# A change to a kernel

A Trainium2 kernel in Tile for eight cores. Each change is traced through the code before it is run; then its result is given, and at the end why.

## The inputs

From the reference program:

~~~python
D_MODEL = 2048
BATCH = 1
SEQ = 256
DEPTH = 2
ROPE_THETA = 10000.0
LN_EPS = 1e-5
RET_HEADS = 4
RET_HEAD_DIM = 256
RET_WIDTH = RET_HEADS * RET_HEAD_DIM
RET_CHUNK = 128
CONV_CHANNELS = D_MODEL - RET_WIDTH
CONV_TAPS = 31
EVEN_IN = 4 * RET_WIDTH + 2 * CONV_CHANNELS
DSA_HEADS = 16
DSA_HEAD_DIM = D_MODEL // DSA_HEADS
DSA_KV_HEADS = 4
IDX_HEADS = 16
IDX_DIM = 64
TOPK_MAX = 256
QUERY_BLOCK = 128
ODD_IN = DSA_HEADS * DSA_HEAD_DIM + 2 * DSA_KV_HEADS * DSA_HEAD_DIM + IDX_HEADS * IDX_DIM + IDX_DIM + IDX_HEADS
N_EXPERTS = 16
N_GROUPS = 4
EXPERTS_PER_GROUP = N_EXPERTS // N_GROUPS
TOP_K = 2
EXPERT_FF = 512
N_EVEN = (DEPTH + 1) // 2
N_ODD = DEPTH // 2
DEEPNORM_ALPHA = (2 * DEPTH) ** 0.25
DEEPNORM_BETA = (8 * DEPTH) ** -0.25
kernel_name = 'hybrid_retention_conformer_dsa_moe'
f32 = jnp.float32
_drawn_inputs = setup_float32
def setup_float32(seed: int = 0) -> dict:
    key = jax.random.key(0)
    ks = jax.random.split(key, 18)
    def nrm(k, shape, scale):
        return jax.random.normal(k, shape, f32) * scale
    return {
        'x': nrm(ks[0], (BATCH, SEQ, D_MODEL), 1.0),
        'even_w_in': nrm(ks[1], (N_EVEN, D_MODEL, EVEN_IN), D_MODEL ** -0.5),
        'even_ret_gn_g': 1.0 + nrm(ks[2], (N_EVEN, RET_WIDTH), 0.02),
        'even_conv_w': nrm(ks[3], (N_EVEN, CONV_TAPS, CONV_CHANNELS), CONV_TAPS ** -0.5),
        'even_conv_b': nrm(ks[4], (N_EVEN, CONV_CHANNELS), 0.02),
        'even_conv_ln_g': 1.0 + nrm(ks[5], (N_EVEN, CONV_CHANNELS), 0.02),
        'even_conv_ln_b': nrm(ks[6], (N_EVEN, CONV_CHANNELS), 0.02),
        'even_w_out': nrm(ks[7], (N_EVEN, D_MODEL, D_MODEL), D_MODEL ** -0.5 * DEEPNORM_BETA),
        'odd_w_in': nrm(ks[8], (N_ODD, D_MODEL, ODD_IN), D_MODEL ** -0.5),
        'odd_w_out': nrm(ks[9], (N_ODD, DSA_HEADS * DSA_HEAD_DIM, D_MODEL), (DSA_HEADS * DSA_HEAD_DIM) ** -0.5 * DEEPNORM_BETA),
        'mix_ln_g': 1.0 + nrm(ks[10], (DEPTH, D_MODEL), 0.02),
        'mix_ln_b': nrm(ks[11], (DEPTH, D_MODEL), 0.02),
        'moe_w_gu': nrm(ks[12], (DEPTH, N_EXPERTS, D_MODEL, 2 * EXPERT_FF), D_MODEL ** -0.5),
        'moe_w_down': nrm(ks[13], (DEPTH, N_EXPERTS, EXPERT_FF, D_MODEL), EXPERT_FF ** -0.5 * DEEPNORM_BETA),
        'ffn_ln_g': 1.0 + nrm(ks[14], (DEPTH, D_MODEL), 0.02),
        'ffn_ln_b': nrm(ks[15], (DEPTH, D_MODEL), 0.02),
        'router_w': nrm(ks[16], (D_MODEL, N_EXPERTS), D_MODEL ** -0.5),
        'router_b': nrm(ks[17], (N_EXPERTS,), 0.01),
    }
def setup_float32(seed=0):
    import zlib
    import numpy as np
    out = dict(_drawn_inputs(seed))
    spreads = {}
    factors = {'even_ret_gn_g': 4.18,
     'even_conv_ln_b': 2.804,
     'even_conv_b': 3.498,
     'even_conv_ln_g': 3.01}
    for name, (base, spread) in spreads.items():
        noise = np.random.default_rng([zlib.crc32(name.encode()), seed]).standard_normal(out[name].shape)
        drawn = base * np.exp(spread * noise) if base else spread * noise
        out[name] = __import__('jax').numpy.asarray(drawn.astype(out[name].dtype))
    for name, factor in factors.items():
        out[name] = (out[name] * factor).astype(out[name].dtype)
    return out
def setup_inputs():
    return {k: jnp.asarray(v).astype(jnp.bfloat16) for k, v in setup_float32(0).items()}
~~~

## The kernel

This version passes the check below. Parts that the changes do not touch are left out, as marked.

~~~python
import numpy as np
import ml_dtypes
import concourse.bass as bass
from concourse import mybir
from concourse.replica_groups import get_cc_xor_peer_info
BF = mybir.dt.bfloat16
F32 = mybir.dt.float32
F16 = mybir.dt.float16
ALU = mybir.AluOpType
ACT = mybir.ActivationFunctionType
AX = mybir.AxisListType
ALPHA = 4.0 ** 0.25
EPS = 1e-5
GROUPS = [list(range(8))]
NEG = -1e30
def input_shard_spec():
    return {
        "even_w_in": (None, "hbm", None),
        "moe_w_gu": (None, ("core_a", "core_b", "hbm"), None, None),
        "moe_w_down": (None, ("core_a", "core_b", "hbm"), None, None),
        "odd_w_out": (None, ("core_a", "core_b", "hbm"), None),
    }
def _tables():
# ... lines 24 to 27 left out
    for R in range(8):
# ... lines 29 to 32 left out
    def rot(n):
        m = np.zeros((n, n), f32)
        for d in range(n // 2):
            m[d + n // 2, d] = -1.0
            m[d, d + n // 2] = 1.0
        return m
# ... lines 39 to 50 left out
    def cs(half):
        inv = (10000.0 ** (-np.arange(half, dtype=np.float64) / half)).astype(f32)
        ang = pos[:, None] * inv[None, :]
        return np.cos(ang.astype(np.float64)).T.astype(f32), np.sin(ang.astype(np.float64)).T.astype(f32)
    t["rope"] = np.concatenate(cs(128), 1).astype(np.float16)
    t["rope64"] = np.concatenate([np.tile(m, (2, 1)) for m in cs(64)], 1).astype(f32)
    t["rope32"] = np.concatenate([np.tile(m, (4, 1)) for m in cs(32)], 1).astype(f32)
    blk = ((i[:, None] % 16 == i[None, :] % 16) & (i[:, None] // 64 == i[None, :] // 64)) / 2048.0
    t["tf"] = np.concatenate([blk, np.tile(np.arange(64)[None] - 1000.0, (128, 1))], 1).astype(f32)
# ... lines 60 to 69 left out
    for r in range(8):
        for hh in range(2):
            selh[r, 64 + 2 * r + hh, hh] = 1.0
        for a in range(2):
            for p in range(16):
                T = a * 128 + r * 16 + p
# ... lines 76 to 79 left out
def kernel(tc, ins, outs):
    from contextlib import ExitStack
    with ExitStack() as es:
        es.enter_context(tc.manual_schedule())
        _body(tc, ins, outs, es)
def _body(tc, ins, outs, es):
# ... lines 86 to 89 left out
    T = {k: nc.inline_tensor(v, name="tb_" + k) for k, v in _tables().items()}
    cp = es.enter_context(tc.sbuf_pool(name="const", bufs=1))
    wp = es.enter_context(tc.sbuf_pool(name="wts", bufs=13))
    ap_ = es.enter_context(tc.sbuf_pool(name="acts", bufs=1))
    sp = es.enter_context(tc.sbuf_pool(name="small", bufs=2))
    pp = es.enter_context(tc.psum_pool(name="ps", bufs=8))
    p0_open = ExitStack()
    p0 = p0_open.enter_context(tc.sbuf_pool(name="phase0", bufs=1))
    V, S, G, PE = nc.vector, nc.scalar, nc.gpsimd, nc.tensor
# ... lines 99 to 101 left out
    def btile(pool, *args, **kw):
        if not branch:
            return pool.tile(*args, **kw)
        k = kw["name"] + kw.pop("key", "")
        if k not in kept:
            kept[k] = pool.tile(*args, **kw)
        return kept[k]
    def psum(shape, dt=F32):
        if rotation and dt == F32:
            t = rotation.pop(0)
            rotation.append(t)
            v = t[:, 0:int(np.prod(shape[1:]))]
            return v.rearrange("p (a b) -> p a b", a=shape[1]) if len(shape) == 3 else v
        return pp.tile(shape, dt, name="ps", tag="ps")
    flip = [0]
    def evac(o, i):
        flip[0] ^= 1
        if flip[0]:
            V.tensor_copy(o, i)
        else:
            S.copy(o, i)
    def warm(n, rhs):
        ps = psum([128, 512])
        for i in range(n):
            PE.matmul(ps[:], lhsT=ident, rhs=rhs, start=True, stop=True)
    ld = nc.sync.dma_start
    gld = nc.gpsimd.dma_start
    ident_t = cp.tile([128, 128], BF, name="ident")
    ld(out=ident_t[:], in_=T["id"][:])
    ident = ident_t[:]
    rope0 = p0.tile([128, 512], F16, name="rope0")
    nc.scalar.dma_start(out=rope0[:], in_=T["rope"][:])
    rcos, rsin = rope0[:, 0:256], rope0[:, 256:512]
    tb = cp.tile([128, 320], BF, name="tb")
# ... lines 136 to 139 left out
    tf = cp.tile([128, 192], F32, name="tf")
    nc.scalar.dma_start(out=tf[:], in_=T["tf"][:])
    blk, iota = tf[:, 0:128], tf[:, 128:192]
    pid = nc.sync.partition_id()
    head = pid // 2
    xt = ap_.tile([128, 2, 1024], BF, name="xt", tag="htok")
    for a in range(2):
        for i in range(2):
            ld(out=xt[:, a, i * 512:(i + 1) * 512], in_=x[a * 128:(a + 1) * 128, bass.ds((pid % 2) * 1024 + i * 512, 512)])
    pids = nc.scalar.partition_id()
    pidv = nc.vector.partition_id()
    pidg = nc.gpsimd.partition_id()
    def rowb(nm, src, n=128):
        t = p0.tile([128, n], BF, name="rb_" + nm)
        gld(out=t[:], in_=src.broadcast_to([128, n]))
        return t
    cw = p0.tile([31, 128], BF, name="cw")
    gld(out=cw[:], in_=ins["even_conv_w"][0][:, bass.ds(pidg * 128, 128)])
    cb = p0.tile([1, 128], BF, name="cb")
# ... lines 159 to 163 left out
    def wld(out, in_):
        stream.append((out, in_))
    def pump(n=10 ** 6):
        for o_, i_ in stream[:n]:
            ld(out=o_, in_=i_)
        del stream[:n]
    def hold(ap):
        t = sp.tile([1, 4], ap.dtype, name="hold")
        ld(out=t[:], in_=ap)
    def wseg(src, offs, n, kk=0):
        t = wp.tile([128, 16, 256], BF, name="ring", tag="ring")
        kk = 512 // n
        for c, off in enumerate(offs):
            sl = slice(off, off + n) if isinstance(off, int) else bass.ds(off, n)
            for i in range(0, 16, kk):
                wld(out=t[:, i:i + kk, c * n:(c + 1) * n], in_=src[:, i:i + kk, sl])
        return t
    def wrows(srcs):
        t = wp.tile([128, 2, 2048], BF, name="ring", tag="ring")
        for i, sr in enumerate(srcs):
            for c in range(4):
                wld(out=t[:, i, c * 512:(c + 1) * 512], in_=sr[:, c * 512:(c + 1) * 512])
        return t
    def whalf(src, offs):
        t = wp.tile([128, 16, 256], BF, name="ring", tag="ring")
        for c, off in enumerate(offs):
            for i, j in ((0, 2), (2, 4), (4, 6), (6, 8)):
                wld(out=t[:, c * 8 + i:c * 8 + j, :], in_=src[:, i:j, bass.ds(off, 256)])
        return t[:].rearrange("p (c k) f -> p c k f", c=2)
# ... lines 193 to 198 left out
    dec = p0.tile([128, 386], F16, name="dec")
    selh = cp.tile([128, 2], F32, name="selh")
    wo = ins["even_w_out"][0]
    w_o0 = wrows([wo[bass.ds(pid * 128 + 1024, 128), :], wo[bass.ds(pid * 128, 128), :]])
    pump()
    xrow = ap_.tile([96, 2048], BF, name="xrow", tag="m_y")
    rb = cp.tile([32, 16], BF, name="rb")
    def act_loads():
        sld = nc.scalar.dma_start
        for a in range(2):
            sld(out=xrow[(a + 1) * 32:(a + 1) * 32 + 16, :], in_=x[bass.ds(pids * 16 + a * 128, 16), :])
        sld(out=dec[:], in_=T["dec"][:].rearrange("r p q -> p r q")[:, bass.ds(pids, 1)].rearrange("p o q -> p (o q)"))
        sld(out=xrow[0:16, :].rearrange("c (p e) -> c p e", e=16), in_=ins["router_w"].rearrange("(c p) e -> c p e", p=128))
        sld(out=rb[:], in_=ins["router_b"][:].unsqueeze(0).broadcast_to([32, 16]))
    def moe_weights(l):
        W = [[{}, []] for e in range(2)]
# ... lines 215 to 219 left out
        for e in range(2):
            for c in range(2):
                W[e][1].append(wp.tile([128, 2, 2048], BF, name="ring", tag="ring"))
# ... lines 223 to 228 left out
    PUMP = [34, 18, 3, 41, 4, 10, 17, 27, 22, 13, 3, 99]
    pump(PUMP.pop(0))
    ones = cp.tile([128, 128], BF, name="ones")
    G.memset(ones[:], 1.0)
    mhalf = cp.tile([128, 2], F32, name="mhalf")
    G.memset(mhalf[:], -0.5)
    u = ap_.tile([128, 286], F16, name="u")
    G.memset(u[:, 0:30], 0.0)
    ident16 = cp.tile([128, 128], F16, name="ident16")
    V.tensor_copy(ident16[:], ident)
    identf = cp.tile([128, 128], F32, name="identf")
    V.tensor_copy(identf[:], ident)
    selr = cp.tile([128, 32], F32, name="selr")
    V.tensor_copy(selr[:].rearrange("p (a t) -> p a t", a=2), ident.rearrange("p (a x) -> p a x", a=2)[:, :, 0:16])
    nident = cp.tile([128, 128], BF, name="nident")
    V.tensor_scalar(nident[:], ident, NEG, None, ALU.mult)
    alphaI = cp.tile([128, 128], F32, name="alphaI")
    V.tensor_scalar(alphaI[:], ident, ALPHA, None, ALU.mult)
    def rstd_of(var_ap, n, eps):
        P = var_ap.shape[0]
        r = sp.tile([128, 2], F32, name="rsr")
        src = var_ap
        if eps is not None:
            v = sp.tile([128, 2], F32, name="rsv")
            V.tensor_scalar(v[:P, :n], var_ap, eps, None, ALU.add)
            src = v[:P, :n]
        G.tensor_tensor(r[:P, :n], src, mhalf[:P, :n], ALU.pow)
        return r
    def silu2(o, h_ap, shape, other=None):
        n = int(np.prod(shape[1:]))
        t = btile(sp, [128, 512], F32, name="sg", tag="s2")
        tv = t[:shape[0], :n]
        S.activation(tv, h_ap, ACT.Tanh, scale=0.5)
        if other is None:
            V.scalar_tensor_tensor(o, tv, 1.0, h_ap, ALU.add, ALU.mult)
        else:
            V.scalar_tensor_tensor(tv, tv, 1.0, h_ap, ALU.add, ALU.mult)
            V.scalar_tensor_tensor(o, tv, 0.5, other, ALU.mult, ALU.mult)
    xT = ap_.tile([128, 8, 256], BF, name="xT", tag="xT")
# ... lines 268 to 275 left out
    cwT = p0.tile([128, 31], F32, name="cwT")
    V.tensor_copy(cwT[:], cwf_ps[:])
    diag = ap_.tile([128, 32, 128], BF, name="diag", tag="parth")
    for t in range(31):
        if t % 3:
            V.tensor_scalar(diag[:, t, :], ident, cwT[:, t:t + 1], None, ALU.mult)
        else:
            S.activation(diag[:, t, :], ident, ACT.Copy, scale=cwT[:, t:t + 1])
    odd_v, opp_s = pidv % 2, 1 - pids % 2
    rxs = ap_.tile([128, 2304], F16, name="rxs", tag="recv")
    swaps = {k: (p0.tile([128, n], F16, name="tx_" + k), rxs[:, i * 512:i * 512 + n])
             for i, (k, n) in enumerate((("ab", 512), ("q", 512), ("k", 512), ("v", 512), ("g", 256)))}
    cst_r = p0.tile([128, 8, 12], F32, name="cstr")
    pair_es = ExitStack()
    cc = pair_es.enter_context(tc.collective(replica_groups=GROUPS, shared_outs=[rxs[:], cst_r[:]], sems=6))
    pair_sem = dict(zip(swaps, cc.sems))
    def swap(k):
        for arm in tc.SwitchCoreId([mybir.EngineType.Pool], n=128):
            to = get_cc_xor_peer_info(arm.logical, 1)
            assert to.peer_dma_mask == 0xFFFF
            cc.remote_dma(swaps[k][1], swaps[k][0][:], remote_sem=pair_sem[k], pid=to.peer_pid, routing_id=to.peer_routing_id, dma_engine_mask=to.peer_dma_mask)
    def swapped(k):
        cc.wait_inc(pair_sem[k], 16, acquire=[swaps[k][1]])
        return swaps[k][1]
    def projT(w, seg):
        ps = psum([128, 2, 256])
        for c in range(2):
            for k in range(8):
                PE.matmul(ps[:, c, :], lhsT=w[:, seg, k, c * 128:(c + 1) * 128], rhs=xT[:, k, :], start=c == 0 and k == 0, stop=c == 1 and k == 7)
        return ps
    def projN(w, seg):
        ps = psum([128, 2, 256])
        for a in range(2):
            for k in range(8):
                PE.matmul(ps[:, a, :], lhsT=xT[:, k, a * 128:(a + 1) * 128], rhs=w[:, seg, k, :], start=a == 0 and k == 0, stop=a == 1 and k == 7)
        return ps
    def flat(ps):
        return ps[:].rearrange("p a b -> p (a b)")
    gnh = p0.tile([128, 128], F32, name="gnh")
# ... lines 315 to 325 left out
    sg = sp.tile([128, 512], F32, name="sg", tag="s2")
    gab = sp.tile([128, 512], F32, name="gab", tag="s2")
# ... lines 328 to 337 left out
    def rope_feat(part_, k, nm):
        ps = p0.tile([128, 2, 256], F32, name="qk", bufs=2)
        V.tensor_tensor(flat(ps), flat(part_), swaps[k][1], ALU.add)
        o = p0.tile([128, 2, 256], F16, name=nm)
        t = [sp.tile([128, 256], F32, name="rt", tag="s1", bufs=4) for _ in range(4)]
        V.tensor_tensor(t[0][:], ps[:, 0, :], rcos, ALU.mult)
        V.tensor_tensor(t[3][:], ps[:, 0, :], rsin, ALU.mult)
        V.tensor_tensor(t[1][:], ps[:, 1, :], rsin, ALU.mult)
        V.tensor_tensor(t[2][:], ps[:, 1, :], rcos, ALU.mult)
        V.tensor_tensor(o[:, 0, :], t[0][:], t[1][:], ALU.subtract)
        V.tensor_tensor(o[:, 1, :], t[2][:], t[3][:], ALU.add)
        return o
    ps_cv = [psum([128, 128]) for a in range(2)]
    cstat = p0.tile([128, 2, 6], F32, name="cstat")
    cy = p0.tile([128, 2, 128], F32, name="cy")
# ... lines 353 to 360 left out
    for a in range(2):
        S.copy(cy[:, a], ps_cv[a][:])
    inc = cc.remote_dma_broadcast_einops(cst_r[:], cstat[:].rearrange("p a s -> p (a s)"), remote_sem=cc.sems[5], repeat="R p f -> S p R f")
    cc.wait_inc(cc.sems[5], inc, acquire=[cst_r[:]])
    ps_v = projN(w_vg, 0)
    S.copy(swaps["v"][0][:], flat(ps_v))
    swap("v")
    swapped("v")
    PT = p0.tile([128, 2, 256], F16, name="PT")
# ... lines 370 to 377 left out
    mixT = p0.tile([128, 2, 256], F16, name="mixT")
    cmv = p0.tile([128, 2, 2], F32, name="cmv")
    cst_v = cst_r[:].rearrange("p r (a s) -> p a r s", a=2)
    cst_c = p0.tile([128, 2, 48], F32, name="cstc")
# ... lines 382 to 389 left out
    vs = p0.tile([128, 2, 256], F16, name="vs")
# ... lines 391 to 397 left out
    xo = ap_.tile([128, 512], F32, name="xo")
# ... lines 399 to 407 left out
    zc = sp.tile([128, 2, 128], F32, name="cz", tag="s1", bufs=4)
# ... lines 409 to 412 left out
    zt = sp.tile([128, 256], F32, name="zt", tag="s1", bufs=4)
    zf = zc[:].rearrange("p a d -> p (a d)")
    S.activation(zt[:], zf, ACT.Tanh, scale=0.5)
    mv = p0.tile([128, 2, 2], F32, name="rmv")
    st = p0.tile([128, 2, 6], F32, name="rst")
# ... lines 418 to 422 left out
    gs_ = sp.tile([128, 2, 128], F32, name="gs", tag="s1", bufs=4)
    V.tensor_tensor(gs_[:], ps_g[:, :, bass.ds(odd_v * 128, 128)], swaps["g"][1].rearrange("p (a f) -> p a f", a=2), ALU.add)
    gf = gs_[:].rearrange("p a d -> p (a d)")
    gt_ = sp.tile([128, 256], F32, name="gt", tag="s1", bufs=4)
    S.activation(gt_[:], gf, ACT.Tanh, scale=0.5)
    cvo = p0.tile([128, 2, 128], F16, name="cvo")
# ... lines 429 to 433 left out
    lnr = ap_.tile([4, 8, 512], BF, name="lnr", tag="xT")
# ... lines 435 to 437 left out
    sgg = p0.tile([128, 2, 128], F32, name="sgg")
# ... lines 439 to 442 left out
    ro = p0.tile([128, 2, 128], F16, name="ro")
    yn = sp.tile([128, 2, 128], F32, name="ryn", tag="s1", bufs=4)
# ... lines 445 to 448 left out
    def alloc_part(nm):
        t = ap_.tile([128, 2, 2, 1024], F16, name=nm, tag="parth")
        return [t[:, nh] for nh in range(2)]
    def out_tile(lhs, ws, part, nh, a, n, ps=None, i0=0, add=False):
        ps = psum([128, 512]) if ps is None else ps
        c0 = nh * 1024 + n * 512
        o = part[nh][:, a, n * 512:(n + 1) * 512]
        if add == "any":
            add = not flip[0]
            flip[0] ^= add
            if not add:
                PE.matmul(ps[:], lhsT=ident16[:], rhs=o, start=True, stop=False)
                i0 = -1
        for i in range(max(i0, 0), len(ws)):
            PE.matmul(ps[:], lhsT=lhs[i][:, a * 128:(a + 1) * 128], rhs=ws[i][:, c0:c0 + 512], start=i == 0 and i0 == 0, stop=i == len(ws) - 1)
        if add:
            V.tensor_tensor(o, o, ps[:], ALU.add)
        else:
            evac(o, ps[:])
    def out_proj(lhs, ws, part, nh, add=False):
        for a in range(2):
            for n in range(2):
                out_tile(lhs, ws, part, nh, a, n, add=add)
    def resid(res):
        pss = [psum([128, 256]) for _ in range(2)]
        for f in range(2):
            PE.matmul(pss[f][:], lhsT=alphaI[:], rhs=res[:, f * 256:(f + 1) * 256], start=True, stop=False)
        return pss
    def a2a_ln(part, ps, l, i, nm, dt=F16, hb_first=False, enter=None):
        rt = ap_.tile([128, 2, 2, 1024], F16, name="recv", tag="recv")
        recv = [rt[:, nh] for nh in range(2)]
        cuts = (2, 2) if i == 0 and l == 1 else (1, 1)
        wds = [1024 // c for c in cuts]
        pieces = [(nh, slice(n * wds[nh], n * wds[nh] + wds[nh])) for nh in range(2) for n in range(cuts[nh])]
        with tc.collective(replica_groups=GROUPS, shared_outs=[recv[nh][:, :, s] for nh, s in pieces], sems=len(pieces)) as cc:
            for sem, (nh, s) in zip(cc.sems, pieces):
                inc = cc.remote_dma_broadcast_einops(recv[nh][:, :, s], part[nh][:, :, s], remote_sem=sem, rearrange="R (S p) a f -> S (R p) a f", sizes={"S": 8})
            if stream:
                hold(part[1][0:1, 1, 512:516])
                pump(PUMP.pop(0))
            for sem, (nh, s) in zip(cc.sems, pieces):
                cc.wait_inc(sem, inc, acquire=[recv[nh][:, :, s]])
        if enter is not None:
            enter()
        for nh in range(2):
            for b in range(2):
                for f in range(2):
                    for a in range(2):
                        g = a * 2 + nh
                        c0 = b * 512 + f * 256
                        PE.matmul(ps[f][g * 32:(g + 1) * 32, :], lhsT=sel[:, b, :], rhs=recv[nh][:, a, c0:c0 + 256], start=False, stop=b == 1, tile_position=(0, g * 32))
            if i == l == 0:
                warm(nh, recv[nh][:, 0, 0:512])
            elif i == 0 or dt != BF and nh:
                warm(2 if nh else 3, recv[nh][:, 0, 0:512])
        mv = sp.tile([128, 2, 2], F32, name="lmv")
        sq = sp.tile([128, 512], F32, name="sq", tag="s2")
        S.activation(sq[:, 0:256], ps[0][:], ACT.Square, accum_out=mv[:, 0, 1:2])
        V.reduce_sum(mv[:, 1, 0:1], ps[1][:], axis=AX.X)
        S.activation(sq[:, 256:512], ps[1][:], ACT.Square, accum_out=mv[:, 1, 1:2])
        V.reduce_sum(mv[:, 0, 0:1], ps[0][:], axis=AX.X)
        p2 = psum([128, 2, 2])
        PE.matmul(p2[:].rearrange("p a b -> p (a b)"), lhsT=blk, rhs=mv[:].rearrange("p a b -> p (a b)"), start=True, stop=True)
        if dt != BF:
            warm(3 if l else 6, recv[1][:, 0, 0:512])
        mm = sp.tile([128, 2], F32, name="lmm")
        V.reduce_sum(mm[:], p2[:].rearrange("p f k -> p k f"), axis=AX.X)
        ms = sp.tile([128, 1], F32, name="lms")
        V.tensor_tensor(ms[:], mm[:, 0:1], mm[:, 0:1], ALU.mult)
        v = sp.tile([128, 1], F32, name="lv")
        V.scalar_tensor_tensor(v[:], mm[:, 1:2], EPS, ms[:], ALU.add, ALU.subtract)
        r = rstd_of(v[:], 1, None)
        hp = sp.tile([128, 512], F32, name="hp", tag="s2")
        for f in range(2):
            sl = slice(f * 256, f * 256 + 256)
            V.scalar_tensor_tensor(hp[:, sl], ps[f][:], mm[:, 0:1], lt[i][:, l, sl], ALU.subtract, ALU.mult)
        hb = sp.tile([128, 512], dt, name="hb", tag="s3", bufs=3)
        if dt == BF:
            for f in range(2):
                sl = slice(f * 256, f * 256 + 256)
                V.scalar_tensor_tensor(hb[:, sl], hp[:, sl], r[:, 0:1], lt[i][:, 2 + l, sl], ALU.mult, ALU.add)
            return None, hb
        if l == 1:
            hb_first = True
        h = ap_.tile([128, 512], F32, name=nm)
        if hb_first:
            for f in range(2):
                sl = slice(f * 256, f * 256 + 256)
                V.scalar_tensor_tensor(hb[:, sl], hp[:, sl], r[:, 0:1], lt[i][:, 2 + l, sl], ALU.mult, ALU.add)
        def full():
            V.scalar_tensor_tensor(h[:], hp[:], r[:, 0:1], lt[i][:, 2 + l], ALU.mult, ALU.add)
            return h
        if l == 1:
            return (hp, r, full), hb
        full()
        if not hb_first:
            S.copy(hb[:], h[:])
        return h, hb
    GATHER = dict(repeat="R (a j p) f -> S (R p) a j f", sizes={"j": 4, "a": 2})
    nxt = {}
    def opener(outs_of, sems):
        def enter():
            stack = ExitStack()
            tiles = outs_of()
            cc = stack.enter_context(tc.collective(replica_groups=GROUPS, shared_outs=[t[:] for t in tiles], sems=sems))
            nxt["x"] = (stack, cc, *tiles)
        return enter
    open_gather = opener(lambda: (ap_.tile([128, 2, 4, 512], F16, name="ht", tag="htok"), ap_.tile([128, 2, 2], F32, name="gater", tag="gater")), 2)
    open_hT = opener(lambda: (ap_.tile([128, 2, 8, 256], F16, name="hT", tag="htok"),), 2)
    open_out = opener(lambda: (ap_.tile([128, 2, 4, 512], BF, name="hout", tag="htok"),), 4)
    def gather_route(h, hb, l):
        stack, cc, ht, gr = nxt.pop("x")
        with stack:
            inc = cc.remote_dma_broadcast_einops(ht[:], hb[:], remote_sem=cc.sems[0], **GATHER)
            hold(hb[0:1, 508:512])
            pump(PUMP.pop(0))
            gate, ps_r = route(h, hb, l)
            hold(gate[0:1, 0:4])
            pump(PUMP.pop(0))
            inc2 = cc.remote_dma_broadcast_einops(gr[:], gate[:], remote_sem=cc.sems[1], rearrange="R (a p) (S e) -> S (R p) a e", sizes={"S": 8, "a": 2})
            cc.wait_inc(cc.sems[1], inc2, acquire=[gr[:]])
            cc.wait_inc(cc.sems[0], inc, acquire=[ht[:]])
        return ht, gr, ps_r
    def logits(h, evs, then=None):
        hT_ = sp.tile([128, 4, 128], F32, name="rhT", tag="s2")
        hv = hT_[:].rearrange("p c (j a t) -> p a c j t", j=4, a=2)
        for q in range(2):
            pt = psum([128, 256])
            for c in range(2):
                PE.transpose(pt[:, c * 128:(c + 1) * 128], h[:, (q * 2 + c) * 128:(q * 2 + c + 1) * 128], identf[:])
            pv = pt[:].rearrange("p (c a j t) -> p a c j t", c=2, a=2, j=4)
            for a in range(2):
                evs[q * 2 + a](hv[:, a, q * 2:q * 2 + 2], pv[:, a])
        if then:
            then()
        lg = psum([32, 16])
        n = 0
        for c in range(4):
            for j in range(4):
                PE.matmul(lg[:], lhsT=hT_[:, c, j * 32:(j + 1) * 32], rhs=rwf[:, j * 4 + c, :], start=n == 0, stop=n == 15)
                n += 1
        return lg
    def route(h, hb, l):
        if l:
            hp, r, full = h
            p32 = psum([32, 1])
            r32 = sp.tile([32, 1], F32, name="r32")
            def rows():
                PE.matmul(p32[:], lhsT=selr[:], rhs=r[:, 0:1], start=True, stop=True)
                S.copy(r32[:], p32[:])
            raw = logits(hp, [S.copy, S.copy, S.copy, V.tensor_copy], rows)
            warm(13, hb[:])
            lg = sp.tile([32, 16], F32, name="lgn")
            V.scalar_tensor_tensor(lg[:], raw[:], r32[:, 0:1], betalg[:], ALU.mult, ALU.add)
        else:
            lg = logits(h, [S.copy, S.copy, V.tensor_copy, V.tensor_copy])
            ps_r = resid(h)
        th = sp.tile([32, 16], F32, name="th")
        S.activation(th[:], lg[:], ACT.Tanh, scale=0.5)
        if l == 0:
            S.copy(betalg[:], logits(betaf, [S.copy] * 4)[:])
        sl = sp.tile([32, 4, 4], F32, name="sl")
        V.scalar_tensor_tensor(sl[:].rearrange("p g y -> p (g y)"), th[:], 0.5, rbh[:], ALU.mult, ALU.add)
        aff = sp.tile([32, 4, 4], F32, name="aff")
        V.tensor_scalar(aff[:].rearrange("p g y -> p (g y)"), th[:], 0.5, 0.5, ALU.mult, ALU.add)
        gt = sp.tile([32, 4, 4, 4], F32, name="r_gt")
        V.tensor_tensor(gt[:], sl[:].unsqueeze(2).broadcast_to([32, 4, 4, 4]), sl[:].unsqueeze(3).broadcast_to([32, 4, 4, 4]), ALU.is_gt)
        cnt = sp.tile([32, 4, 4], F32, name="r_cnt")
        V.reduce_sum(cnt[:].rearrange("p g y -> p (g y)"), gt[:].rearrange("p g y z -> p (g y) z"), axis=AX.X)
        t2 = sp.tile([32, 4, 4], F32, name="r_t2")
        V.scalar_tensor_tensor(t2[:], cnt[:], 1.5, sl[:], ALU.is_lt, ALU.mult)
        ta = sp.tile([32, 4, 4], F32, name="r_ta")
        V.scalar_tensor_tensor(ta[:], cnt[:], 1.5, aff[:], ALU.is_lt, ALU.mult)
        gs = sp.tile([32, 4], F32, name="r_gs")
        V.reduce_sum(gs[:], t2[:], axis=AX.X)
        gm = sp.tile([32, 1], F32, name="r_gm")
        V.reduce_max(gm[:], gs[:], axis=AX.X)
        mk = sp.tile([32, 4, 4], F32, name="r_mk")
        ws = sp.tile([32, 1], F32, name="r_ws")
        V.scalar_tensor_tensor(mk[:], gs[:].unsqueeze(2).broadcast_to([32, 4, 4]), gm[:, 0:1], ta[:], ALU.is_ge, ALU.mult, accum_out=ws[:])
        wr = sp.tile([32, 1], F32, name="r_wr")
        V.reciprocal(wr[:], ws[:])
        gate = sp.tile([32, 16], F32, name="r_gate")
# ... lines 632 to 635 left out
    def moe(ht, gr, W, part, pieces):
        m = sp.tile([128, 2, 2], BF, name="m_m")
        V.tensor_scalar(m[:], gr[:], 0.0, None, ALU.is_gt)
        pps = psum([128, 2, 2])
        PE.matmul(pps[:, 0, :], lhsT=tri, rhs=m[:, 0, :], start=True, stop=True)
        PE.matmul(pps[:, 1, :], lhsT=ones[:], rhs=m[:, 0, :], start=True, stop=False)
        PE.matmul(pps[:, 1, :], lhsT=tri, rhs=m[:, 1, :], start=False, stop=True)
        pos = sp.tile([128, 4], F32, name="m_pos")
        V.scalar_tensor_tensor(pos[:], m[:].rearrange("p a e -> p (a e)"), -1000.0, pps[:].rearrange("p a e -> p (a e)"), ALU.mult, ALU.add)
        pcn = psum([128, 2])
        for a in range(2):
            PE.matmul(pcn[:], lhsT=ones[:], rhs=m[:, a, :], start=a == 0, stop=a == 1)
        engines = (mybir.EngineType.PE, mybir.EngineType.Activation, mybir.EngineType.DVE)
        cf = sp.tile([1, 1], F32, name="m_cf")
        ci = sp.tile([1, 1], mybir.dt.int32, name="m_ci")
        def overflow_flag():
            V.reduce_max(cf[:], pcn[0:1, :], axis=AX.X)
            V.tensor_scalar(ci[:], cf[:], 64.0, None, ALU.is_gt)
        def overflow():
            branch.append(True)
            acts2 = [sp.tile([128, 4, 64], F16, name=f"m_actf{e}", bufs=1) for e in range(2)]
            for base in (64, 128, 192):
                _, GT2 = moe_in(ht, gr, pos, base, xg=xg)
                moe_up(xg, W, acts2)
                moe_down(acts2, GT2, W, part, True)
            branch.clear()
            kept.clear()
        xg, GT = moe_in(ht, gr, pos, 0, overflow_flag)
        acts = [sp.tile([128, 4, 64], F16, name=f"m_act{e}", bufs=1) for e in range(2)]
        moe_up(xg, W, acts)
        moe_down(acts, GT, W, part, False)
        pump(pieces)
        over = nc.values_load(ci[:], engines=engines, min_val=0, max_val=1)
        with tc.If(over > 0, preferred_fallthrough_block=False):
            rotation.extend(pp.tile([128, 512], F32, name="ps", tag="ps") for i in range(5))
            overflow()
            if pieces == 0:
                warm(30, ht[:, 0, 0, :])
            rotation.clear()
    def moe_in(ht, gr, pos, base, then=None, xg=None):
# ... lines 676 to 679 left out
        P = btile(sp, [128, 2, 2, 64], BF, name="m_P")
        Pf = P[:].rearrange("p a e s -> p (a e) s")
        V.tensor_tensor(Pf, iota.unsqueeze(1).broadcast_to([128, 4, 64]), pos[:].unsqueeze(2).broadcast_to([128, 4, 64]), ALU.is_equal)
        if then is not None:
            then()
            warm(2, ht[:, 0, 0, :])
        Pg = btile(sp, [128, 2, 128], F16, name="m_Pg")
        V.tensor_tensor(Pg[:].rearrange("p a (e s) -> p (a e) s", e=2), Pf, gr[:].rearrange("p a e -> p (a e)").unsqueeze(2).broadcast_to([128, 4, 64]), ALU.mult)
        Pa = P[:].rearrange("p a e s -> p a (e s)")
        if xg is None:
            xg = ap_.tile([128, 16, 128], F16, name="m_xg", tag="xT")
        hv = ht[:].rearrange("p a j f -> p a (j f)")
        for c4 in range(4):
            ps = psum([128, 4, 128])
# ... lines 694 to 697 left out
        GT = btile(sp, [128, 256], F16, name="m_GT")
# ... lines 699 to 703 left out
    def moe_up(xg, W, acts):
        for e in range(2):
            act = acts[e]
            gts = W[e][0]
            for hf in range(2):
                pa = psum([128, 2, 64])
                pb = psum([128, 2, 64])
                for ps, c in ((pa, hf), (pb, 2 + hf)):
                    for m2 in range(2):
                        for k in range(16):
                            PE.matmul(ps[:, m2, :], lhsT=gts[c][:, k, m2 * 128:(m2 + 1) * 128], rhs=xg[:, k, e * 64:(e + 1) * 64], start=k == 0, stop=k == 15)
                silu2(act[:, hf * 2:hf * 2 + 2, :].rearrange("p a b -> p (a b)"), pa[:].rearrange("p a b -> p (a b)"), [128, 128], other=pb[:].rearrange("p a b -> p (a b)"))
    def moe_down(acts, GT, W, part, add):
        ysb = btile(ap_, [128, 2048], F16, name="m_y", tag="m_y")
        def down(n):
            ps = psum([128, 512])
            for k in range(4):
                for e in range(2):
                    dn = W[e][1]
                    PE.matmul(ps[e * 64:(e + 1) * 64, :], lhsT=acts[e][:, k, :], rhs=dn[k // 2][:, k % 2, n * 512:(n + 1) * 512], start=k == 0, stop=k == 3, tile_position=(0, e * 64))
            S.copy(ysb[:, n * 512:(n + 1) * 512], ps[:])
        def outs_(n):
            for a in range(2):
                flip[0] = int(a == 1 and n > 1)
                out_tile([GT], [ysb], part, n // 2, a, n % 2, add=add)
        down(0)
        down(1)
        outs_(0)
        down(2)
        outs_(1)
        down(3)
        outs_(2)
        outs_(3)
    part = alloc_part("part0")
    lhs, ws = [mixT[:, 1, :], mixT[:, 0, :]], [w_o0[:, 0, :], w_o0[:, 1, :]]
    tiles = [(nh, a, n) for nh in range(2) for a in range(2) for n in range(2)]
    early = {}
    for t in tiles[:5]:
        nh, a, n = t
        early[t] = psum([128, 512])
        PE.matmul(early[t][:], lhsT=lhs[0][:, a * 128:(a + 1) * 128], rhs=ws[0][:, nh * 1024 + n * 512:nh * 1024 + n * 512 + 512], start=True, stop=False)
    for a in range(2):
        PE.transpose(pt[:, a * 128:(a + 1) * 128], ro[:, a], ident16[:])
        V.tensor_copy(mixT[:, 0, a * 128:(a + 1) * 128], pt[:, a * 128:(a + 1) * 128])
    for t in tiles:
        nh, a, n = t
        if t in early:
            out_tile(lhs, ws, part, nh, a, n, early[t], 1)
        else:
            out_tile(lhs, ws, part, nh, a, n)
    rwf = cp.tile([128, 16, 16], F32, name="rwf")
    ps = psum([128, 16, 16], BF)
    for e in range(16):
        PE.transpose(ps[:, e, :], xrow[0:16, e:2048:16], ident[0:16, 0:16])
    V.tensor_copy(rwf[:], ps[:].rearrange("p e c -> p c e"))
    lt = []
    for i in range(2):
        t = cp.tile([128, 4, 512], BF, name=f"lt{i}")
        for c in range(4):
            ps = psum([128, 512])
            PE.matmul(ps[:], lhsT=selj[0:4, :], rhs=lnr[:, i * 4 + c, :], start=True, stop=True)
            evac(t[:, c, :], ps[:])
        lt.append(t)
    betalg = cp.tile([32, 16], F32, name="betalg")
    betaf = cp.tile([128, 512], F32, name="betaf")
    S.copy(betaf[:], lt[0][:, 3])
    rbh = cp.tile([32, 16], F32, name="rbh")
    V.tensor_scalar(rbh[:], rb[:], 0.5, None, ALU.add)
    self_ = cp.tile([128, 2, 32], F32, name="self")
    V.tensor_copy(self_[:], sel)
    V.tensor_copy(selh[:], dec[:, 384:386])
    ps_r = resid(xo)
    warm(2, xt[:, 0, 0:512])
    p0_open.close()
    p1 = es.enter_context(tc.sbuf_pool(name="attn", bufs=1))
    rp32 = p1.tile([128, 512], F32, name="rp32")
    wld(out=rp32[:], in_=T["rope32"][:])
    tb2 = cp.tile([128, 512], BF, name="tb2")
    wld(out=tb2[:], in_=T["tb2"][:])
    rot64, dup, rotdup, rot128 = (tb2[:, o:o + 128] for o in range(0, 512, 128))
    ow = ins["odd_w_in"][0].rearrange("(k p) c -> p k c", p=128)
    wA = wp.tile([128, 16, 256], BF, name="ring", tag="ring")
    for i in range(4):
        wld(out=wA[:, i * 4:(i + 1) * 4, 128:208], in_=ow[:, i * 4:(i + 1) * 4, 4096:4176])
    for i in range(4):
        wld(out=wA[:, i * 4:(i + 1) * 4, 0:128], in_=ow[:, i * 4:(i + 1) * 4, bass.ds(pid * 128 + 3072, 128)])
    wq1 = wseg(ow, [pid * 256], 256)
    rp64 = p1.tile([128, 512], F32, name="rp64")
    wld(out=rp64[:], in_=T["rope64"][:])
    cmk = p1.tile([32, 256], F32, name="cmk")
    wld(out=cmk[:], in_=T["cmask"][:].rearrange("r p q -> p r q")[:, bass.ds(pid, 1)].rearrange("p o q -> p (o q)"))
    wkv = wseg(ow, [head * 128 + 2048, head * 128 + 2560], 128)
    w_o1 = wrows([ins["odd_w_out"][0][i * 128:(i + 1) * 128, :] for i in range(2)])
    W1 = moe_weights(1)
    h, hb = a2a_ln(part, ps_r, 0, 0, "h0", enter=open_gather)
    ht, gr, ps_r = gather_route(h, hb, 0)
    part = alloc_part("part1")
    moe(ht, gr, W0, part, PUMP.pop(0))
    h, hb = a2a_ln(part, ps_r, 0, 1, "o0", hb_first=True, enter=open_hT)
    hTo = sp.tile([128, 512], F16, name="hTo", tag="s3", bufs=3)
    stack, cc, hT = nxt.pop("x")
    with stack:
        for f in range(2):
            pt = psum([128, 256], F16)
            for c in range(2):
                PE.transpose(pt[:, c * 128:(c + 1) * 128], hb[:, (f * 2 + c) * 128:(f * 2 + c + 1) * 128], ident16[:])
            S.copy(hTo[:, f * 256:(f + 1) * 256], pt[:])
            inc = cc.remote_dma_broadcast_einops(hT[:, f], hTo[:, f * 256:(f + 1) * 256], remote_sem=cc.sems[f], repeat="R p f -> S p R f")
        for f in range(2):
            cc.wait_inc(cc.sems[f], inc, acquire=[hT[:, f]])
    hold(hTo[0:1, 508:512])
    pump(PUMP.pop(0))
    ps_r = resid(h)
    warm(5, hb[:])
    hTv = [hT[:, f].rearrange("p R (c a j t) -> p c j a R t", c=2, j=4, a=2) for f in range(2)]
    def projF(w, c0, M, mid=None):
        ps = psum([128, 256])
        i = 0
        for c in range(4):
            if c == 2 and mid is not None:
                mid()
            for j in range(4):
                PE.matmul(ps[:M, :], lhsT=w[:, j * 4 + c, c0:c0 + M], rhs=hTv[c // 2][:, c % 2, j], start=i == 0, stop=i == 15)
                i += 1
        return ps
    def rope_sum(o, x_, r_, tab):
        t1 = sp.tile([128, 256], F32, name="rp1", tag="s1", bufs=4)
        t2 = sp.tile([128, 256], F32, name="rp2", tag="s1", bufs=4)
        V.tensor_tensor(t1[:], x_, tab[:, 0:256], ALU.mult)
        V.tensor_tensor(t2[:], r_, tab[:, 256:512], ALU.mult)
        V.tensor_tensor(o, t1[:], t2[:], ALU.add)
    ps_k = projF(wA, 128, 80)
    kx = p1.tile([64, 256], F16, name="kx")
    V.tensor_copy(kx[:], ps_k[:64, :])
    kw = sp.tile([80, 256], F32, name="kw", tag="s1", bufs=4)
    S.copy(kw[:], ps_k[:80, :])
    ps_kd = [psum([128, 256]) for _ in range(2)]
    ps_w = psum([128, 2, 2])
    def kdup():
        for i, m in enumerate((dup, rotdup)):
            PE.matmul(ps_kd[i][:], lhsT=m[0:64, :], rhs=kx[:], start=True, stop=True)
        for a in range(2):
            PE.matmul(ps_w[:, a, :], lhsT=kw[:, a * 128:(a + 1) * 128], rhs=selh[0:80, :], start=True, stop=True)
    ps_q = projF(wA, 0, 128, mid=lambda: kdup())
    qx = p1.tile([128, 256], F16, name="qx")
    S.copy(qx[:], ps_q[:])
    ps_qr = psum([128, 256])
    PE.matmul(ps_qr[:], lhsT=rot64, rhs=qx[:], start=True, stop=True)
    kiT = p1.tile([128, 256], F16, name="kiT")
    rope_sum(kiT[:], ps_kd[0][:], ps_kd[1][:], rp32)
    wi = p1.tile([128, 2, 2], F32, name="wi")
    V.tensor_copy(wi[:], ps_w[:])
    qiT = p1.tile([128, 256], F16, name="qiT")
    rope_sum(qiT[:], ps_q[:], ps_qr[:], rp32)
    pss = [psum([128, 2, 256]) for hh in range(2)]
    def scores():
        for a in range(2):
            for hh in range(2):
                PE.matmul(pss[hh][:, a, :], lhsT=qiT[hh * 64:(hh + 1) * 64, a * 128:(a + 1) * 128], rhs=kiT[hh * 64:(hh + 1) * 64, :], start=True, stop=True)
    ps_q0 = projF(wq1, 0, 128, mid=scores)
    scp = p1.tile([128, 2, 256], F32, name="scp")
    r1, t0 = [], []
    for a in range(2):
        r1.append(sp.tile([128, 256], F32, name="scr1", tag="s1", bufs=4))
        S.activation(r1[a][:], pss[1][:, a, :], ACT.Relu)
        t0.append(sp.tile([128, 256], F32, name="sct0", tag="s1", bufs=4))
        V.tensor_scalar(t0[a][:], pss[0][:, a, :], 0.0, wi[:, a, 0:1], ALU.max, ALU.mult)
    for a in range(2):
        V.scalar_tensor_tensor(scp[:, a, :], r1[a][:], wi[:, a, 1:2], t0[a][:], ALU.mult, ALU.add)
    scr = p1.tile([128, 2, 256], F32, name="scr")
    with tc.collective(replica_groups=GROUPS, shared_outs=[scr[:]], sems=1) as cc:
        (s,) = cc.sems
        inc = cc.remote_dma_broadcast_einops(scr[:], scp[:], remote_sem=s, rearrange="R (S p) a f -> S (R p) a f", sizes={"S": 8})
        cc.wait_inc(s, inc, acquire=[scr[:]])
    hold(scp[0:1, 1, 0:4])
    pump(PUMP.pop(0))
    aqT = p1.tile([128, 2, 256], F16, name="aqT")
    akT = p1.tile([128, 256], F16, name="akT")
    def rot_in(ps, scale):
        x16 = p1.tile([128, 256], F16, name="x16", bufs=3)
        S.activation(x16[:], ps[:], ACT.Copy, scale=scale)
        return x16
    def rot_mm(x16, ps):
        PE.matmul(ps[:], lhsT=rot128, rhs=x16[:], start=True, stop=True)
    x0 = rot_in(ps_q0, 128.0 ** -0.5)
    r0 = psum([128, 256])
    ps_q1 = projF(wq1, 128, 128, mid=lambda: rot_mm(x0, r0))
    x1 = rot_in(ps_q1, 128.0 ** -0.5)
    rope_sum(aqT[:, 0, :], x0[:], r0[:], rp64)
    ps_sc = psum([32, 256])
    r1 = psum([128, 256])
    def sc_sum():
        rot_mm(x1, r1)
        for a in range(2):
            PE.matmul(ps_sc[:], lhsT=self_[:, a, :], rhs=scr[:, a, :], start=a == 0, stop=a == 1)
    ps_ak = projF(wkv, 0, 128, mid=sc_sum)
    xk = rot_in(ps_ak, 1.0)
    rope_sum(aqT[:, 1, :], x1[:], r1[:], rp64)
    rk = psum([128, 256])
    rot_mm(xk, rk)
    cmk2 = p1.tile([32, 256], F32, name="cmk2")
    V.tensor_scalar(cmk2[:], cmk[:], -1.0, None, ALU.is_lt)
    wk = p1.tile([32, 256], F32, name="wk")
    V.tensor_tensor(wk[:], ps_sc[:], cmk[:], ALU.add)
    for i in range(8):
        m8 = sp.tile([32, 8], F32, name="m8")
        V.max(out=m8[:], in_=wk[:])
        V.match_replace(out=wk[:], in_to_replace=m8[:], in_values=wk[:], imm_value=-3e38)
    bo = p1.tile([32, 256], BF, name="bo")
    V.scalar_tensor_tensor(bo[:], wk[:], -2e38, cmk2[:], ALU.is_gt, ALU.max)
    bias = p1.tile([128, 2, 256], BF, name="bias")
    with tc.collective(replica_groups=GROUPS, shared_outs=[bias[:]], sems=1) as cc:
        (s,) = cc.sems
        inc = cc.remote_dma_broadcast_einops(bias[:], bo[:], remote_sem=s, repeat="R (a p) f -> S (R p) a f", sizes={"a": 2})
        cc.wait_inc(s, inc, acquire=[bias[:]])
    hold(bo[0:1, 0:4])
    pump(PUMP.pop(0))
    rope_sum(akT[:], xk[:], rk[:], rp64)
    ps_v = projF(wkv, 128, 128)
    vx = p1.tile([128, 256], F16, name="vx")
    S.copy(vx[:], ps_v[:])
    av = p1.tile([128, 2, 128], F16, name="av")
    pt = psum([128, 2, 128], F16)
    for a in range(2):
        PE.transpose(pt[:, a, :], vx[:, a * 128:(a + 1) * 128], ident16[:])
    S.copy(av[:], pt[:])
    warm(18, vx[:].unsqueeze(1).broadcast_to([128, 2, 256]))
    L = []
    for a in range(2):
        Wd = (a + 1) * 128
        ps = psum([128, 2, Wd])
        for hh in range(2):
            PE.matmul(ps[:, hh, :], lhsT=aqT[:, hh, a * 128:(a + 1) * 128], rhs=akT[:, :Wd], start=hh == 0, stop=False)
        L.append(ps)
    warm(1, akT[:].unsqueeze(1).broadcast_to([128, 2, 256]))
    Ps, oT = [], ap_.tile([128, 2, 256], F16, name="oT")
    for a in range(2):
        Wd = (a + 1) * 128
        PE.matmul(L[a][:], lhsT=nident[:], rhs=bias[:, a, :Wd].unsqueeze(1).broadcast_to([128, 2, Wd]), start=False, stop=True)
    warm(6, akT[:].unsqueeze(1).broadcast_to([128, 2, 256]))
    for a in range(2):
        Wd = (a + 1) * 128
        nm = sp.tile([128, 2], F32, name="anm")
        V.reduce_max(nm[:], L[a][:], axis=AX.X, negate=True)
        Pb = sp.tile([128, 2, 256], F16, name="aP")
        sm = sp.tile([128, 2], F32, name="asm")
        for hh in range(2):
            S.activation(Pb[:, hh, :Wd], L[a][:, hh, :], ACT.Exp, bias=nm[:, hh:hh + 1], accum_out=sm[:, hh:hh + 1])
        Ps.append((Pb, sm))
    part = alloc_part("part2")
    lhs, ws = [oT[:, 0, :], oT[:, 1, :]], [w_o1[:, 0, :], w_o1[:, 1, :]]
    PTs = p1.tile([128, 2, 2, 2, 128], F16, name="aPT")
    def normT(a):
        Wd = (a + 1) * 128
        Pb, sm = Ps[a]
        ri = sp.tile([128, 2], F32, name="ari")
        V.reciprocal(ri[:], sm[:])
        for hh in range(2):
            V.tensor_scalar(Pb[:, hh, :Wd], Pb[:, hh, :Wd], ri[:, hh:hh + 1], None, ALU.mult)
        pt = psum([128, 2, 2, 128], F16)
        for hh in range(2):
            for st in range(a + 1):
                PE.transpose(pt[:, hh, st, :], Pb[:, hh, st * 128:(st + 1) * 128], ident16[:])
        V.tensor_copy(PTs[:, a, :, :a + 1, :], pt[:, :, :a + 1, :])
    def pv(a):
        po = psum([128, 2, 128])
        for st in range(a + 1):
            PE.matmul(po[:], lhsT=av[:, st, :], rhs=PTs[:, a, :, st, :], start=st == 0, stop=st == a)
        S.copy(oT[:, :, a * 128:(a + 1) * 128], po[:])
    normT(0)
    warm(1, akT[:].unsqueeze(1).broadcast_to([128, 2, 256]))
    pv(0)
    normT(1)
    out_tile(lhs, ws, part, 0, 0, 0)
    out_tile(lhs, ws, part, 0, 0, 1)
    pv(1)
    out_tile(lhs, ws, part, 1, 0, 0)
    out_tile(lhs, ws, part, 0, 1, 0)
    out_tile(lhs, ws, part, 0, 1, 1)
    out_tile(lhs, ws, part, 1, 0, 1)
    out_tile(lhs, ws, part, 1, 1, 0)
    out_tile(lhs, ws, part, 1, 1, 1)
    h, hb = a2a_ln(part, ps_r, 1, 0, "h1", enter=open_gather)
    ht, gr, ps_r = gather_route(h, hb, 1)
    part = alloc_part("part3")
    moe(ht, gr, W1, part, 0)
    _, hb = a2a_ln(part, ps_r, 1, 1, "o1", BF, enter=open_out)
    ov = out[0].rearrange("(a q) (j f) -> q a j f", a=2, j=4)
    pieces = [(f, a) for f in range(2) for a in range(2)]
    stack, cc, ht = nxt.pop("x")
    with stack:
        for s, (f, a) in zip(cc.sems, pieces):
            inc = cc.remote_dma_broadcast_einops(ht[:, a, :, f * 256:(f + 1) * 256], hb[a * 64:(a + 1) * 64, f * 256:(f + 1) * 256], remote_sem=s, repeat="R (j p) f -> S (R p) j f", sizes={"j": 4})
        for s, (f, a) in zip(cc.sems, pieces):
            cc.wait_inc(s, inc, acquire=[ht[:, a, :, f * 256:(f + 1) * 256]])
    for f, a in pieces:
        (nc.scalar if a else nc.sync).dma_start(out=ov[:, a, :, f * 256:(f + 1) * 256], in_=ht[:, a, :, f * 256:(f + 1) * 256])
~~~

## The check

Each version is built for the chip and then run in the instruction-level simulator with its race detector on. The run must end, and the outputs must be finite and agree with the reference within bounds. A version can fail by a data race, a semaphore race, a deadlock, NaN or inf, wrong values, a read of memory that it has not written, or a refusal by the build. The simulator fills memory that was never written with NaN and refuses most reads of bytes that still belong to an earlier tile. Tile gives a tile its slot at its first write; tiles of one tag take their slots in the order in which the code first writes them, while other ready work may be reordered; a deadlock over slots is found when the kernel is built. The race detector takes semaphore waits and drains, with what follows from them, as order. Queue order serves between TensorE's matmuls and transposes, except in the row-tile case below; on another engine it does not order a compute instruction's write after an earlier compute instruction's read, whatever the distance. It also counts as data races, when nothing orders them, two engines on one PSUM bank and 32-partition quadrant, reads included; two matmuls from different row tiles of one tiling mode into one bank and quadrant; and two Pool instructions in which different Q7 cores both read or both write the same 16 partitions, the cores being counted from each operand's start partition. A wait on an engine's compute instruction covers its earlier compute instructions. Most reads of SBUF or PSUM bytes last written under another tensor's name are refused, padding included.

## Change 1, to the kernel above

~~~diff
--- before.py
+++ after.py
@@ -555,7 +555,7 @@
         return enter
     open_gather = opener(lambda: (ap_.tile([128, 2, 4, 512], F16, name="ht", tag="htok"), ap_.tile([128, 2, 2], F32, name="gater", tag="gater")), 2)
     open_hT = opener(lambda: (ap_.tile([128, 2, 8, 256], F16, name="hT", tag="htok"),), 2)
-    open_out = opener(lambda: (ap_.tile([128, 2, 4, 512], BF, name="hout", tag="htok"),), 4)
+    open_out = opener(lambda: hout, 4)
     def gather_route(h, hb, l):
         stack, cc, ht, gr = nxt.pop("x")
         with stack:
@@ -776,7 +776,7 @@
     warm(2, xt[:, 0, 0:512])
     p0_open.close()
     p1 = es.enter_context(tc.sbuf_pool(name="attn", bufs=1))
-    rp32 = p1.tile([128, 512], F32, name="rp32")
+    rp32 = p1.tile([128, 512], F32, name="rp32", tag="d0")
     wld(out=rp32[:], in_=T["rope32"][:])
     tb2 = cp.tile([128, 512], BF, name="tb2")
     wld(out=tb2[:], in_=T["tb2"][:])
@@ -788,7 +788,7 @@
     for i in range(4):
         wld(out=wA[:, i * 4:(i + 1) * 4, 0:128], in_=ow[:, i * 4:(i + 1) * 4, bass.ds(pid * 128 + 3072, 128)])
     wq1 = wseg(ow, [pid * 256], 256)
-    rp64 = p1.tile([128, 512], F32, name="rp64")
+    rp64 = p1.tile([128, 512], F32, name="rp64", tag="d1")
     wld(out=rp64[:], in_=T["rope64"][:])
     cmk = p1.tile([32, 256], F32, name="cmk")
     wld(out=cmk[:], in_=T["cmask"][:].rearrange("r p q -> p r q")[:, bass.ds(pid, 1)].rearrange("p o q -> p (o q)"))
@@ -861,7 +861,7 @@
             for hh in range(2):
                 PE.matmul(pss[hh][:, a, :], lhsT=qiT[hh * 64:(hh + 1) * 64, a * 128:(a + 1) * 128], rhs=kiT[hh * 64:(hh + 1) * 64, :], start=True, stop=True)
     ps_q0 = projF(wq1, 0, 128, mid=scores)
-    scp = p1.tile([128, 2, 256], F32, name="scp")
+    scp = p1.tile([128, 2, 256], F32, name="scp", tag="d3")
     r1, t0 = [], []
     for a in range(2):
         r1.append(sp.tile([128, 256], F32, name="scr1", tag="s1", bufs=4))
@@ -952,7 +952,7 @@
         Ps.append((Pb, sm))
     part = alloc_part("part2")
     lhs, ws = [oT[:, 0, :], oT[:, 1, :]], [w_o1[:, 0, :], w_o1[:, 1, :]]
-    PTs = p1.tile([128, 2, 2, 2, 128], F16, name="aPT")
+    PTs = p1.tile([128, 2, 2, 2, 128], F16, name="aPT", tag="d2")
     def normT(a):
         Wd = (a + 1) * 128
         Pb, sm = Ps[a]
@@ -985,16 +985,29 @@
     out_tile(lhs, ws, part, 1, 1, 1)
     h, hb = a2a_ln(part, ps_r, 1, 0, "h1", enter=open_gather)
     ht, gr, ps_r = gather_route(h, hb, 1)
+    hout = [p1.tile([128, 4, 256], BF, name=f"hout{i}", tag=f"d{i}") for i in range(4)]
+    for t in hout:
+        G.memset(t[:], 0.0)
     part = alloc_part("part3")
     moe(ht, gr, W1, part, 0)
     _, hb = a2a_ln(part, ps_r, 1, 1, "o1", BF, enter=open_out)
     ov = out[0].rearrange("(a q) (j f) -> q a j f", a=2, j=4)
     pieces = [(f, a) for f in range(2) for a in range(2)]
-    stack, cc, ht = nxt.pop("x")
+    stack, cc, *_ = nxt.pop("x")
+    def senders(arm):
+        return sum(bin(get_cc_xor_peer_info(arm.logical + r, r).peer_dma_mask).count("1") for r in range(8))
+    def block(f, a):
+        return hout[f * 2 + a][:]
     with stack:
-        for s, (f, a) in zip(cc.sems, pieces):
-            inc = cc.remote_dma_broadcast_einops(ht[:, a, :, f * 256:(f + 1) * 256], hb[a * 64:(a + 1) * 64, f * 256:(f + 1) * 256], remote_sem=s, repeat="R (j p) f -> S (R p) j f", sizes={"j": 4})
-        for s, (f, a) in zip(cc.sems, pieces):
-            cc.wait_inc(s, inc, acquire=[ht[:, a, :, f * 256:(f + 1) * 256]])
+        for arm in tc.SwitchCoreId([mybir.EngineType.Pool], n=128):
+            r = arm.logical % 8
+            to = get_cc_xor_peer_info(arm.logical, r)
+            for s, (f, a) in zip(cc.sems, pieces):
+                for j in range(4):
+                    p0_ = a * 64 + j * 16
+                    cc.remote_dma(hout[f * 2 + a][r * 16:(r + 1) * 16, j, :], hb[p0_:p0_ + 16, f * 256:(f + 1) * 256], remote_sem=s, pid=to.peer_pid, routing_id=to.peer_routing_id, dma_engine_mask=to.peer_dma_mask)
+            if r == 0:
+                for s, (f, a) in zip(cc.sems, pieces):
+                    cc.wait_inc(s, 4 * senders(arm), acquire=[block(f, a)])
     for f, a in pieces:
-        (nc.scalar if a else nc.sync).dma_start(out=ov[:, a, :, f * 256:(f + 1) * 256], in_=ht[:, a, :, f * 256:(f + 1) * 256])
+        (nc.scalar if a else nc.sync).dma_start(out=ov[:, a, :, f * 256:(f + 1) * 256], in_=block(f, a))
~~~

### Trace

1. The hunks, in order.
 - `open_out` now passes `lambda: hout` instead of one `[128, 2, 4, 512]` BF tile of tag `htok`; its sems stay 4.
 - `rp32`, `rp64`, `scp` and `PTs` in pool `attn` get the tags `d0`, `d1`, `d3`, `d2`.
 - After the second `gather_route`, four tiles `hout0..3` of `[128, 4, 256]` BF take tags `d0..d3`, each cleared by `G.memset`.
 - `senders` and `block` are new helpers.
 - The final broadcast becomes 16 `cc.remote_dma` per arm, aimed at the peer `arm.logical` xor `r`. The wait stands under `if r == 0`.
 - The output DMAs read `block(f, a)` instead of slices of `ht`.

2. Closure and unpacking. `hout` is assigned in `_body` after the lambda is made, but the lambda runs only inside `a2a_ln(part, ps_r, 1, 1, "o1", BF, enter=open_out)`, which comes later. `shared_outs=[t[:] for t in tiles]` gets four APs, and `stack, cc, *_` accepts the six-element tuple. This closes.

3. Slot sizes. `rp32` and `rp64` are 512 * 4 = 2048 B per partition. `scp` is 2 * 256 * 4 = 2048 B. `PTs` is 2 * 2 * 2 * 128 * 2 = 2048 B. Each `hout` is 4 * 256 * 2 = 2048 B. The pool does not grow, and `htok` loses a user.

4. Slot order. On `d0`, `rp32` is written by the pumped load and last read by `rope_sum(qiT...)`. On `d1`, `rp64` is last read by `rope_sum(akT...)`. On `d2`, `PTs` is last read in `pv(1)`. On `d3`, `scp` is read by its remote DMA and by `hold(scp[0:1, 1, 0:4])`. All stand before the memsets in the text, and none depends on a later `hout` access. Can the memset wait on something behind it on Pool? The older readers are V, PE, the sync DMA and a send whose collective has already been left; no cycle appears.

5. The memset's operand. `G.memset(t[:], 0.0)` writes bf16 in SBUF over 128 partitions, which Pool may do; the memory it is barred from is PSUM. These are the first writes under the names `hout0..3`, so every byte that a core later stores has been written under its own name.

6. Order of memset against remote writes. Could another core's data land in core 0 before its memset and be erased? The memsets precede `moe`; the collective naming these tiles in `shared_outs` is entered afterwards, through `enter()` in `a2a_ln`. A collective's ready signals are awaited by its peers, and the shared outputs bind that signal to the memsets as earlier accesses. The remote data is then later than the clear on core 0.

7. Layout. The old pattern is `"R (j p) f -> S (R p) j f"`: row `a*64 + j*16 + p` of sender R lands at partition `R*16 + p`, index j. The new loop, first trip f=0, a=0, j=0, r=0: `hout0[0:16, 0, :]` from `hb[0:16, 0:256]`. Middle trip f=0, a=1, j=2, r=3: `p0_` = 96, `hout1[48:64, 2, :]` from `hb[96:112, 0:256]`. Last trip f=1, a=1, j=3, r=7: `p0_` = 112, `hout3[112:128, 3, :]` from `hb[112:128, 256:512]`. The shapes are `[16, 256]` on both sides, and the eight senders' partitions are disjoint. `ov[:, a, :, f*256:...]` is `[128, 4, 256]`, which matches `block(f, a)`. The data that core 0 assembles is right.

8. Who receives. With `r = arm.logical % 8`, the peer is `arm.logical` xor r. Core 1 xor 1 is core 0; core 3 xor 3 is core 0; core 7 xor 7 is core 0; core 0 xor 0 is itself. All 16 transfers of every core therefore end in core 0. The old `remote_dma_broadcast_einops` had an S axis that delivered to all eight cores. No printed line now delivers anything into `hout` on cores 1 to 7.

9. Semaphore count. On core 0 each semaphore serves one (f, a) with four transfers per sender. `senders(arm)` adds the mask populations of the eight senders, `get_cc_xor_peer_info(arm.logical + r, r)`, for logical a multiple of 8. With masks of 0xFFFF the sum is 128 and the wait is 4 * 128 = 512, matching 8 senders * 4 transfers * 16. The `swapped` code waits 16 for one transfer with the full mask, which agrees. If a farther peer had a narrower mask, the count follows the mask; a 16-row transfer divides by such an engine count. The wait is for the full total, so an intermediate count cannot pass it. As the Trainium skill's DMA page states, only the full increment means that all data landed.

10. Can core 0 hang? Pool issues its own 16 transfers before the first wait, and the other seven cores send without waiting for core 0's result. Their own four semaphores are neither raised nor waited on. No cycle shows. Whether an xor of 0 has peer information is not visible.

11. Order of the final stores on core 0. The wait with `acquire=[block(f, a)]` is in a Pool arm. The sync and scalar DMAs come after the whole switch and depend on accesses to `hout` made in it. Tile therefore places a wait on Pool's block before them. No unordered pair is found here.

12. The final stores on the other cores. The loop `for f, a in pieces:` stands outside the switch and outside `if r == 0`, so all eight cores execute it. On core 5, say, `hout0..3` were cleared by `G.memset` and never written again: its sends went to core 0, and its wait was omitted. Core 5 stores 4 * `[128, 4, 256]` zeros over the whole of `out[0]`. The values are finite and no unwritten byte is read, but the final layer norm's output is not zero. In the earlier code each core held and stored the complete result.

13. Does some line make cores 1 to 7's `out` irrelevant? `input_shard_spec` covers inputs only, and no line restricts the result to core 0. The check asks that the outputs agree with the reference. If only core 0's copy were compared, the version would come through; that is not printed.

14. Weighing. Slots, layout, count and order on core 0 close. The certain fact is that seven of the eight cores store the memset's zeros as their output. Nothing earlier is found that would stop the run, so the likeliest failure is finite wrong values on cores 1 to 7. The remaining doubt is whether those copies are compared at all.

Verdict before the run: it gives wrong values (chance of passing: 42 in 100).

### Result

The version passed the check.

## Why change 1 passed

A near version was refused by the build:

~~~text
ValueError: Not enough space for pool "attn" with 28.53125 kb per partition, max_allocated=0 in MemoryType.SB. There was 21.34375 kb per partition left
Pool allocated at kernel.py:778
~~~

From that version to this one (the hunks that bear on the fault; 2 others are left out):

~~~diff
--- before.py
+++ after.py
@@ -777,7 +777,5 @@
     p0_open.close()
     p1 = es.enter_context(tc.sbuf_pool(name="attn", bufs=1))
-    hout = p1.tile([128, 2, 4, 512], BF, name="hout")
-    G.memset(hout[:], 0.0)
-    rp32 = p1.tile([128, 512], F32, name="rp32")
+    rp32 = p1.tile([128, 512], F32, name="rp32", tag="d0")
     wld(out=rp32[:], in_=T["rope32"][:])
     tb2 = cp.tile([128, 512], BF, name="tb2")
@@ -791,5 +789,5 @@
         wld(out=wA[:, i * 4:(i + 1) * 4, 0:128], in_=ow[:, i * 4:(i + 1) * 4, bass.ds(pid * 128 + 3072, 128)])
     wq1 = wseg(ow, [pid * 256], 256)
-    rp64 = p1.tile([128, 512], F32, name="rp64")
+    rp64 = p1.tile([128, 512], F32, name="rp64", tag="d1")
     wld(out=rp64[:], in_=T["rope64"][:])
     cmk = p1.tile([32, 256], F32, name="cmk")
@@ -864,5 +862,5 @@
                 PE.matmul(pss[hh][:, a, :], lhsT=qiT[hh * 64:(hh + 1) * 64, a * 128:(a + 1) * 128], rhs=kiT[hh * 64:(hh + 1) * 64, :], start=True, stop=True)
     ps_q0 = projF(wq1, 0, 128, mid=scores)
-    scp = p1.tile([128, 2, 256], F32, name="scp")
+    scp = p1.tile([128, 2, 256], F32, name="scp", tag="d3")
     r1, t0 = [], []
     for a in range(2):
@@ -955,5 +953,5 @@
     part = alloc_part("part2")
     lhs, ws = [oT[:, 0, :], oT[:, 1, :]], [w_o1[:, 0, :], w_o1[:, 1, :]]
-    PTs = p1.tile([128, 2, 2, 2, 128], F16, name="aPT")
+    PTs = p1.tile([128, 2, 2, 2, 128], F16, name="aPT", tag="d2")
     def normT(a):
         Wd = (a + 1) * 128
@@ -988,4 +986,7 @@
     h, hb = a2a_ln(part, ps_r, 1, 0, "h1", enter=open_gather)
     ht, gr, ps_r = gather_route(h, hb, 1)
+    hout = [p1.tile([128, 4, 256], BF, name=f"hout{i}", tag=f"d{i}") for i in range(4)]
+    for t in hout:
+        G.memset(t[:], 0.0)
     part = alloc_part("part3")
     moe(ht, gr, W1, part, 0)
~~~

The nearest risk was space in pool `attn`. The near version allocated `hout` as an extra `[128, 2, 4, 512]` BF tile: 2 * 4 * 512 * 2 = 8192 B, or 8 KiB per partition. Its message gives 28.53125 kb wanted and 21.34375 kb left, an excess of 7.1875 kb. Without those 8 KiB the pool is 20.53125 kb, so 0.8125 kb is spare.

In the passing version, `tag=f"d{i}"` puts four 2048 B tiles into the slots of `rp32`, `rp64`, `PTs` and `scp`, each also 2048 B. The rule is the language's: tiles of one tag share slots. All four earlier tiles have their last use before `G.memset(t[:], 0.0)`, so no slot cycle arises.

The values hold on core 0. Eight senders fill disjoint 16-partition bands of each block, and full masks would give 4 * 128 = 512 per semaphore. By default `wait_inc` executes nothing and only declares that a semaphore will gain a count; the output DMAs after the join wait for the largest announced count, which the join pads on the other arms.

Cores 1 to 7 receive nothing and store the memset's zeros. The pass shows those copies did not fail the comparison; likely only core 0's is judged. No comparison of all eight is shown.

On a chip. No chip run of this version is shown, and a pass in the simulator leaves that open.

The trace in hindsight. Step 14 went wrong in its weighing. Step 12 traced the zeros correctly. Step 13 cited "The check asks that the outputs agree with the reference", which does not say how many copies are compared, and rightly left that doubt open. Step 14 still ranked the zeros as the likeliest failure. The code does show a result gathered on purpose into core 0: every peer is `arm.logical` xor `r`, only `r == 0` announces a count, and the memset gives the other cores defined bytes to store. That made a comparison of one copy at least as plausible, though no printed line settles it.

Step 11 is false in its mechanism: the `wait_inc` in the Pool arm executes nothing, and the stores wait on the announced count itself. Step 10 errs likewise: "before the first wait" names a wait that is not executed, and cores 1 to 7 do not stay without a count, since the join pads them. Steps 3, 4 and 7 stand, as does step 9's total of 512 if all masks are 0xFFFF.

To carry over. When a late buffer is moved into a nearly full pool, add it in bytes and check that each reused tag has a slot at least as large, whose last reader comes earlier. When a result is gathered to one core, establish which copy is compared before counting the others as wrong.
